# A change to a kernel

A Trainium2 kernel in raw Bass. Each change is traced through the code before it is run; then its result is given, and at the end why.

## The inputs

From the reference program:

~~~python
D_MODEL = 2048
BATCH = 1
SEQ = 256
DEPTH = 1
GRID_W = 64
CTX_LEN = 256
EPS = 1e-6
RWKV_HEADS = 16
RWKV_HEAD = 64
RWKV_DIM = RWKV_HEADS * RWKV_HEAD
DECAY_LORA = 96
AAA_LORA = 96
GATE_LORA = 256
N_DIR = 2
DECAY_SCALE = math.exp(-0.5)
LNX_EPS = 64e-5
MLA_HEADS = 16
Q_LORA = 512
KV_LORA = 512
QK_NOPE = 128
QK_ROPE = 64
V_HEAD = 128
ROPE_THETA = 10000.0
ATTN_SCALE = (QK_NOPE + QK_ROPE) ** -0.5
Q_BLOCK = 128
D_FF = 5632
CONV_W = 3
N_BRANCH = 2
RWKV_IN = 3 * RWKV_DIM + N_DIR * DECAY_LORA + N_DIR * AAA_LORA + GATE_LORA
MLA_IN = Q_LORA + KV_LORA + QK_ROPE
GATE_IN = N_BRANCH * D_MODEL
D_IN = RWKV_IN + MLA_IN + GATE_IN
RWKV_SPLITS = [RWKV_DIM, 2 * RWKV_DIM, 3 * RWKV_DIM,
               3 * RWKV_DIM + N_DIR * DECAY_LORA,
               3 * RWKV_DIM + N_DIR * (DECAY_LORA + AAA_LORA)]
DEPTH_2 = 2
D_POOL = D_MODEL // 2
D_ATTN = D_MODEL // 2
D_MIX = D_POOL + D_ATTN
POOL_WINDOWS = (2, 4, 8, 16)
N_POOL_GROUPS = len(POOL_WINDOWS)
O_POOL_V = 0
def setup_inputs(seed=0):
    out = dict(first_inputs(seed))
    for name, value in second_inputs(seed + 1).items():
        if name != "x":
            out[name + "_2"] = value
    return out
def setup_inputs(seed=0):
    import zlib
    import numpy as np
    out = dict(_drawn_inputs(seed))
    spreads = {}
    factors = {'norm_mix_pre': 4.66,
     'norm_mix_post': 8.0,
     'norm_ffn_pre': 6.715,
     'norm_ffn_post': 8.0,
     'rwkv_k_k': 46.211,
     'rwkv_k_a': 6.018,
     'rwkv_lnx_w': 38.494,
     'rwkv_lnx_b': 37.079,
     'mla_q_norm': 8.0,
     'mla_kv_norm': 8.0,
     'gate_b': 8.0,
     'ffn_conv_b': 8.0,
     'norm_w_2': 4.159,
     'pool_scale_2': 6.495,
     'q_norm_w_2': 8.0,
     'k_norm_w_2': 8.0,
     'lambda_q1_2': 3.711,
     'lambda_k1_2': 23.709,
     'lambda_k2_2': 7.969,
     'subln_w_2': 42.324}
    for name, (base, spread) in spreads.items():
        noise = np.random.default_rng([zlib.crc32(name.encode()), seed]).standard_normal(out[name].shape)
        drawn = base * np.exp(spread * noise) if base else spread * noise
        out[name] = __import__('jax').numpy.asarray(drawn.astype(out[name].dtype))
    for name, factor in factors.items():
        out[name] = (out[name] * factor).astype(out[name].dtype)
    return out
~~~

## The kernel

This version passes the check below. Parts that the changes do not touch are left out, as marked.

~~~python
from contextlib import ExitStack
import numpy as np
import concourse.bass as bass
from concourse import mybir
F32 = mybir.dt.float32
F32R = mybir.dt.float32r
ACT = mybir.ActivationFunctionType
ALU = mybir.AluOpType
AX = mybir.AxisListType
P = 128
D = 2048
DC = D // P
TOK = 256
T2 = 2 * TOK
N = 512
EPS = 1e-6
RW = 1024
LORA = 96
MLA0 = 3 * RW + 4 * LORA + 256
GATE0 = MLA0 + 512 + 512 + 64
ATTN_SCALE = (128 + 64) ** -0.5
DECAY_SCALE = float(np.exp(-0.5))
LNX_EPS = 64e-5
CH = 64
FF = 5632
DIFF_SCALE = 64 ** -0.5
LAM_INIT = [0.8 - 0.6 * float(np.exp(-0.3 * l)) for l in range(2)]
POOL_WINDOWS = (2, 4, 8, 16)
# ... lines 29 to 35 stand in the diff
PHASES = [("ckv", 1, 16, 4, 3), ("kpe", 1, 16, 1, 0), ("cq", 1, 16, 4, 3), ("mla", 8, 8, 7, 7),
          ("kv", 4, 16, 4, 3), ("r", 2, 16, 4, 3), ("lora", 1, 16, 4, 3), ("gl", 1, 16, 2, 1),
          ("rwkv", 8, 0, 0, 0), ("gate", 8, 16, 4, 3), ("rproj", 4, 8, 4, 3), ("mproj", 4, 16, 4, 3),
          ("wout", 4, 16, 4, 3), ("ffn0", 1, 32, 8, 6), ("ffn", 10, 48, 8, 18), ("ffn1", 1, 16, 0, 12)]
for _l in range(2):
    PHASES += [(f"poolv{_l}", 2, 16, 4, 3), (f"qkva{_l}", 1, 48, 12, 9), (f"poolg{_l}", 2, 16, 4, 3),
               (f"qkvb{_l}", 1, 48, 12, 9), (f"attng{_l}", 2, 16, 4, 3), (f"out{_l}", 4, 16, 4, 3)]
def _bases():
    chunk, block, done = {}, {}, {}
    c = b = d = 0
    for name, n, nc_, nb, nd in PHASES:
        chunk[name], block[name], done[name] = c, b, d
        c, b, d = c + n * nc_, b + n * nb, d + n * nd
# ... lines 49 to 61 stand in the diff
RED_FFN = [(RED_LATE - RED_MID) * (i + 1) // 10 - (RED_LATE - RED_MID) * i // 10 for i in range(10)]
VEC = [("b_ada", 96), ("mix_pre", 16), ("mix_post", 16), ("ffn_pre", 16), ("ffn_post", 16), ("gate_b", 32),
       ("conv_w0", 44), ("conv_w1", 44), ("conv_w2", 44), ("conv_b", 44), ("q_norm", 4), ("kv_norm", 4),
       ("mu", 30), ("b_ada_2", 96), ("norm_2", 32), ("pool_scale", 16), ("qn_2", 2), ("kn_2", 2),
       ("subln", 2), ("lambda", 8)]
VOFF, _o = {}, 0
for _n, _w in VEC:
    VOFF[_n] = _o
    _o += _w
VCOLS = _o
CONST = [("ident", 128), ("ones", 128), ("bones", 128), ("bmean", 128), ("eps", 2), ("one", 1),
         ("rot", 128), ("cos", 256), ("sin", 256), ("masks", 18 * 64), ("restart", 512), ("eye64", 64),
         ("invcnt", 1024), ("hsel", 2)]
COFF, _o = {}, 0
for _n, _w in CONST:
    COFF[_n] = _o
    _o += _w
CCOLS = _o
# ... lines 80 to 129 left out
def head_constants():
    c = np.zeros((P, HCOLS), np.float32)
    half, row = np.arange(P) // 64, np.arange(P) % 32
    for i, n in enumerate("qk"):
# ... lines 134 to 138 left out
def at(labels, label, it=0, base=0):
    return base + it * len(labels) + labels.index(label) + 1
def red_tile(n):
    if n < RED_OWN:
        return n
    return RED_OWN + (n - RED_OWN) // 2 if n < RED_BOTH else RED_OWN + (RED_BOTH - RED_OWN) // 2 + n - RED_BOTH
def red_first(m):
    return next(n for n in range(RED_ALL) if red_tile(n) == m)
class Own:
    def __init__(self, eng, sem):
        self.eng, self.sem, self.n = eng, sem, 0
    def then(self, ins):
        ins.then_inc(self.sem, 1)
        self.n += 1
        self.eng.wait_ge(self.sem, self.n)
def build(nc, A, out):
    ctx = ExitStack()
    with ctx:
        def sem(name):
            return ctx.enter_context(nc.semaphore(name))
        SBUF0 = 16512
        def sb(name, shape, kb, dt=F32):
            return nc.alloc_sbuf_tensor_at(name, shape, dt, offset=SBUF0 + int(kb * 1024))
        psum = ctx.enter_context(nc.psum_tensor("psum", [P, 8, 512], F32))
        PS = [psum[:, i, :] for i in range(8)]
# ... lines 164 to 170 stand in the diff
        ada_sb = sb("ada_sb", [P, 256], 40)
        sc = sb("sc", [P, DC, 32], 43)
        con = sb("con", [P, CCOLS], 45)
        vec = sb("vec", [P, VCOLS], 64.75)
        mod1 = sb("mod1", [P, 96, 2], 67)
        mod2 = sb("mod2", [P, 96, 2], 67.75)
        gain = sb("gain", [P, DC, 2], 68.5)
        cT = sb("cT", [P, 2, DC, 2], 68.75)
        mu_keep = sb("mu_keep", [P, 30], 69)
        mu_half = sb("mu_half", [P, 30], 69.125)
        lam = sb("lam", [P, 6], 69.25)
        smx = sb("smx", [P, 16], 69.375)
        spare = sb("spare", [P, 1], 69.625)
        D0 = 70
        hhi = sb("hhi", [P, 2, DC, TOK], D0 + 0, F32R)
        hlo = sb("hlo", [P, 2, DC, TOK], D0 + 32, F32R)
        xT = sb("xT", [P, DC, T2], D0 + 96)
# ... lines 188 to 218 left out
        cond_l = sb("cond_l", [P, 2, D], D0 + 121.75)
# ... lines 220 to 301 left out
        v2 = sb("v2", [P, 4, N], D0 + 112)
        pr = sb("pr", [P, 3, 2, T2], D0 + 120)
        red_a = [sb(f"red_a{i}", [P, HALF], D0 + 112 + 4 * i) for i in range(2)]
# ... lines 305 to 307 left out
        cond_c = sb("cond_c", [P, D], D0 + 88)
        junk_1 = sb("junk_1", [P, HALF], 60.5)
# ... lines 310 to 341 left out
        ada_in = [sem(f"ada_in{i}") for i in range(ADA_RAW)]
        ada_hin = [sem(f"ada_hin{i}") for i in range(8)]
        ada_used = sem("ada_used")
# ... lines 345 to 350 left out
        red_done = sem("red_done")
# ... lines 352 to 355 left out
        cond_in3 = sem("cond_in3")
# ... lines 357 to 409 left out
        s_lo = sem("s_lo")
# ... lines 411 to 444 left out
        def units_at(l, k, step):
            return [u for u, first in enumerate(STARTS[l]) if first + LAG[l][step] == k]
# ... lines 447 to 480 left out
        cond_keep = nc.dram_tensor("cond_keep", (P, 2, D), F32, kind="Internal").ap()
# ... lines 482 to 484 left out
        def _(sp):
# ... lines 486 to 494 left out
            def cols(w, col, n=N, r0=0):
# ... lines 496 to 499 left out
            def ada_group(g):
                col = (g + 4) % ADA_HEAD * N
                for kh in range(8):
                    n = 8 * g + kh
                    if n >= 8:
                        sp.wait_ge(ada_used, n - 7)
                    sp.dma_start(ada_head[:, kh, :, :], A["w_ada"][256 * kh:256 * kh + 256, col:col + N].rearrange("(a p) n -> p a n", p=P)).then_inc(ada_hin[kh], 16)
            for g in range(4):
                ada_group(g)
            for r0, r1, g in ((0, 2, 4), (2, 4, 5), (4, 6, 6), (6, 8, 7)):
                seg(cols(w_in, MLA0 + 512, N, r0), C0["ckv"], 2 * r0, 2 * (r1 - r0))
# ... lines 511 to 514 left out
            with sp.Fori(0, 8) as it:
                cu, cq_ = sp.snap(it * N), sp.snap(it * 384)
                seg(cols(A["w_ukv"], cu), C0["mla"] + it * 8, 0, 4)
                seg(cols(A["w_uq"], cq_, 384), C0["mla"] + it * 8, 4, 4)
            with sp.Fori(0, 4) as it:
                col = sp.snap(it * N + RW)
                seg(cols(w_in, col), C0["kv"] + it * 16, 0, 16)
            with sp.Fori(0, 2) as it:
                col = sp.snap(it * N)
# ... lines 524 to 526 left out
            with sp.Fori(0, 8) as it:
                col = sp.snap(it * N + GATE0)
                seg(cols(w_in, col), C0["gate"] + it * 16, 0, 16)
            for name, w in (("rproj", "w_rwkv_proj"), ("mproj", "w_mla_proj"), ("wout", "w_out")):
                n = 8 if name == "rproj" else 16
                with sp.Fori(0, 4) as it:
                    col = sp.snap(it * N)
                    seg(cols(A[w], col), C0[name] + it * n, 0, n)
            def down(row0, row1, c0, lc0):
                for n in range(4):
                    seg(lambda r: A["w_down"][bass.ds((row0, row1)[r], 256), n * N:n * N + N].rearrange("(a p) n -> p a n", p=P),
# ... lines 538 to 540 left out
            with sp.Fori(0, 10) as it:
                c = C0["ffn"] + it * 48
                col, r0, r1 = sp.snap(it * N + N), sp.snap(it * N), sp.snap(it * N + 256)
# ... lines 544 to 546 left out
            down(10 * N, 10 * N + 256, C0["ffn1"], 0)
            for l in range(2):
                w = A["w_in_2"][l]
                def pairs(name, col0):
                    with sp.Fori(0, 2) as it:
                        col = sp.snap(it * N + col0)
                        seg(cols(w, col), C0[f"{name}{l}"] + it * 16, 0, 16)
                def heads(it):
                    for i, col in enumerate((2048, 3072, 4096)):
                        seg(cols(w, it * N + col), C0[f"qkv{'ab'[it]}{l}"], 16 * i, 16)
# ... lines 557 to 561 left out
                with sp.Fori(0, 4) as it:
                    col = sp.snap(it * N)
                    seg(cols(A["w_out_2"][l], col), C0[f"out{l}"] + it * 16, 0, 16)
            for k0, k1 in ((0, 4), (4, 8), (8, 12), (12, 13), (13, 14), (14, 15), (15, 16)):
                sp.wait_ge(blk_free, B0["out1"] + k1)
                sp.dma_start(out[:, k0:k1, :], xall[:, k0:k1, TOK:T2]).then_inc(out_st, 16)
            sp.wait_ge(out_st, 7 * 16)
        @block.gpsimd
        def _(pool):
            for i in range(4):
                pool.dma_start(xT[:, 4 * i:4 * i + 4, :], A["xT"][:, 4 * i:4 * i + 4, :]).then_inc(xT_in[i], 16)
            def reduce_own(m0, m1):
                for m in range(m0, min(m1, RED_OWN)):
                    if m >= 3:
                        pool.wait_ge(red_done, m - 2)
                    pool.dma_start(red_own[m % 3][:, :], A["w_adaT"][m // 2 * P:m // 2 * P + P, m % 2 * HALF:m % 2 * HALF + HALF]).then_inc(own_in[m % 3], 16)
            def reduce_in(n0, n1, bufs=red_raw):
                for m in range(red_tile(n0 - 1) + 1, red_tile(n1 - 1) + 1):
                    pool.wait_ge(red_done, red_first(max(m - 1, RED_OWN)))
                    pool.dma_start(bufs[m % 2][:, :], A["w_adaT"][m // 2 * P:m // 2 * P + P, m % 2 * HALF:m % 2 * HALF + HALF]).then_inc(red_in[m % 2], 16)
# ... lines 582 to 588 stand in the diff
            pool.wait_ge(mla_dve, 8 * len(MLA_DVE))
            pool.dma_start(o_keep, oT[:, :, :]).then_inc(o_saved, 16)
            pool.dma_start(cond_e[:, 0:2, :], A["cond"][:, 0:2, :]).then_inc(cond_in, 16)
            pool.sem_inc(sh_free, 1)
            reduce_own(0, 2)
            n_red = 2
            pool.wait_ge(o_saved, 16)
            pool.dma_start(cond_e[:, 2, :], A["cond"][:, 2, :]).then_inc(cond_in, 16)
            base = 0
            for p_, n in enumerate((RED_KV, RED_KV, RED_KV, RED_R, RED_R, RED_LORA)):
                for m in range(4):
                    if p_:
                        reduce_own(n_red, base + (2 * m + 1) * n // 16 + 3)
                        n_red = base + (2 * m + 1) * n // 16 + 3
                    pool.wait_ge(sh_done, p_ * 4 + m + 2)
                    if p_ < 4:
# ... lines 605 to 610 stand in the diff
                if p_ == 0:
                    pool.wait_ge(cond_ready, 3)
                    pool.dma_start(cond_keep, cond_e[:, 1:3, :]).then_inc(cond_st, 16)
                base += n
                last = base + 3
                reduce_own(n_red, last)
                n_red = last
            pool.wait_ge(cond_st, 16)
            pool.wait_ge(sh_done, 29)
            def keys_in(k0, r0):
                pool.dma_start(k_t[:, :], rkv[bass.ds(k0, 1), :, :].rearrange("o p t -> p (o t)")).then_inc(rw_in, 16)
                pool.dma_start(pv[:, 0:7], A["pvec"][bass.ds(r0, 1), :, :].rearrange("o p t -> p (o t)")).then_inc(rw_in, 16)
            def lora_in(f0):
                pool.dma_start(lw2[0:LORA, 0:2, :], A["w2"][:, :, bass.ds(f0, P)]).then_inc(rw_in, 16)
                pool.dma_start(lw2[0:LORA, 2:4, :], A["a2"][:, :, bass.ds(f0, P)]).then_inc(rw_in, 16)
            def receptance_in(r0):
                pool.dma_start(r_t[:, :], rkv[bass.ds(r0, 1), :, TOK:T2].rearrange("o p t -> p (o t)")).then_inc(rw_in, 16)
# ... lines 628 to 633 left out
            pool.wait_ge(red_done, RED_EARLY)
            for c in range(ADA_RAW):
                ada_half("w_ada", ADA_HEAD * N, 0, 0, c)
            def pair(it, snap, last):
                f0, r0, v1 = snap(it * P), snap(it), snap(it + 17)
                f1, r1, k1 = snap(it * P + P), snap(it + 1), snap(it + 9)
                col, next_ = snap(it * N + ADA_HEAD * N), snap(it * N + ADA_HEAD * N + N)
# ... lines 641 to 651 left out
                for kh in range(ADA_RAW, 8):
                    ada_half("w_ada", col, it, 0, kh)
                if not last:
                    for kh in range(ADA_RAW):
                        ada_half("w_ada", next_, it + 1, 0, kh)
            with pool.Fori(0, 7) as it:
                pair(it, pool.snap, False)
            pair(7, int, True)
            pool.wait_ge(rw_dve, len(FIRST_DVE) + 8 * len(RW_DVE))
            pool.dma_start(pv2[:, :], A["pvec2"][8, :, :]).then_inc(rw_in2, 16)
            pool.wait_ge(rw_in, 9 * 5 * 16)
            pool.wait_ge(v_in, 8 * 16)
            pool.wait_ge(rw_in2, 8 * 2 * 16 + 16)
            pool.wait_ge(rw_dve, RW_END)
            pool.wait_ge(s_lo, 4)
            pool.dma_start(cond_l[:, :, :], cond_keep).then_inc(cond_in2, 16)
            pool.wait_ge(ada_used, 8 * (ADA_HEAD + 8 * ADA_PAIR))
            pool.wait_ge(w_used, C0["gate"] + 8)
# ... lines 670 to 681 stand in the diff
            pool.dma_start(hcon[:, :], A["hconsts"]).then_inc(hcon_in, 16)
            pool.wait_ge(hcon_in, 16)
            pool.wait_ge(crow_in, 16)
            for l in range(2):
                if l == 0:
                    pool.wait_ge(x1_done, 2 * DC)
                else:
                    pool.wait_ge(blk_free, B0["poolv1"])
                pool.dma_start(x2_keep[:, :, l * TOK:T2], xall[:, :, l * TOK:T2]).then_inc(x2_saved, 16)
                pool.wait_ge(x2_saved, 16 * l + 16)
                pool.wait_ge(n_lo, (3 + l) * DC + 8)
                pool.dma_start(pw[:, :, :, :], A["pool_w"][l].rearrange("g (k p) n -> p g k n", p=P)).then_inc(pw_in, 16)
                pool.wait_ge(pw_in, 16 * l + 16)
                if l == 0:
                    pool.dma_start(cond_a[:, :, :], cond_keep).then_inc(cond_in3, 16)
                    reduce_in(RED_LATE, RED_TURN, red_a)
                    pool.wait_ge(cond_in3, 16)
                    pool.wait_ge(at_dve[0], len(AT_DVE[0]))
                    pool.wait_ge(red_done, RED_TURN)
# ... lines 701 to 714 stand in the diff
                        pool.dma_start(xall[:, 8 * i:8 * i + 8, TOK:T2], x2_keep[:, 8 * i:8 * i + 8, TOK:T2]).then_inc(x2_in, 16)
                        pool.wait_ge(x2_in, 32 + 16 * i)
        @block.tensor
        def _(pe):
            def ada_mm(kh, src):
                for kk in range(2):
                    for nh in range(2):
                        t = 32 * (2 * kk + nh)
                        mm = pe.matmul(PS[4][t:t + 32, 0:256], sc[:, 2 * kh + kk, :], src[:, kk, nh * 256:nh * 256 + 256],
                                       start=(kh == 0), stop=(kh == 7), tile_position=(0, t))
# ... lines 725 to 731 stand in the diff
            def ada_final(g):
                pe.wait_ge(ada_out, g + 1)
                for m in range(2):
                    mm = pe.transpose(PS[4][:, 256 + m * P:256 + m * P + P], ada_sb[:, m * P:m * P + P], ident)
                mm.then_inc(ada_fin, 1)
            def seg(c0, lc0, nch, b0, nblk, product, each=True, ready=None, between=None, parts=None, back=0):
                for k in range(nch):
                    slot = (lc0 + k) % HL
                    pe.wait_ge(w_lo, c0 + lc0 + k + 1)
                    if ready is not None:
                        pe.wait_ge(n_lo, ready + k + 1)
                    if parts and k % parts[1] == 0:
                        pe.wait_ge(s_lo, parts[0] + k // parts[1] + 1)
                    for m in range(nblk):
                        if k == 0 and callable(each):
                            each(m)
                        elif k == 0 and each:
                            pe.wait_ge(blk_free, b0 + m - 3 - back)
                        pairs, dst, first = product(m, k, slot)
                        for i, (l, r) in enumerate(pairs):
# ... lines 752 to 801 left out
            pe.wait_ge(mod_ready, ADA_HEAD)
# ... lines 803 to 933 left out
            for it in range(8):
# ... lines 935 to 944 left out
                def from_keys(d):
# ... lines 946 to 948 left out
                    for b in range(2):
                        for i, l in enumerate((b_s[d], k_s[d])):
# ... lines 951 to 960 left out
                def level_b(d, l):
                    if l > 1:
                        act_at(f"X{d}{l - 1}")
                    elif d == 1:
# ... lines 965 to 1119 left out
                for i in range(1, 7):
# ... lines 1121 to 1129 left out
                    if i == 6:
                        ada_final(it + ADA_HEAD)
# ... lines 1132 to 1328 left out
        def _(act):
            own = Own(act, act_own)
            def hi(c0, lcs, width=N):
# ... lines 1332 to 1338 left out
            def ada_take(g):
                act.wait_ge(ada_used, g * 8 + 8)
# ... lines 1341 to 1360 left out
            def shifted_split(T, buf, shift, dst, after, width=N, then=None):
                for k in range(DC):
# ... lines 1363 to 1378 left out
                    if k >= 2:
                        hi(after, [LA + k - 2], width if LA + k - 2 >= 16 else N)
# ... lines 1381 to 1435 left out
            for it in range(8):
# ... lines 1437 to 1451 left out
                for m, dst in enumerate((k_sb[it % 2][:, 0, :], k_sb[it % 2][:, 1, :], v_sb[it % 2][:, 0:2, :], v_sb[it % 2][:, 2:4, :])):
# ... lines 1453 to 1467 left out
                for m, dst in enumerate((qn[it % 2][:, 0, :], qn[it % 2][:, 1, :], qraw[:, :])):
# ... lines 1469 to 1480 left out
            for it in range(4):
# ... lines 1482 to 1494 left out
                elif it == 1:
# ... lines 1496 to 1565 left out
            for it in range(8):
# ... lines 1567 to 1635 left out
                ada_take(it + ADA_HEAD)
# ... lines 1637 to 1642 left out
            for half, dst in enumerate((g_rwkv, g_mla)):
# ... lines 1644 to 1678 left out
            for it in range(4):
                c = C0["wout"] + it * 16
                if it == 0:
# ... lines 1682 to 1685 left out
                    act.wait_ge(s_lo, 4 + 8 + 4)
# ... lines 1687 to 1760 left out
            def out_square(q):
# ... lines 1762 to 1764 left out
                elif q >= 2:
                    act.wait_ge(n_add, A0[X3] + max(1, q - 2))
                act.activation(nsq6[:, q % 2, :], xall[:, q, :], ACT.Square).then_inc(n_sq, 1)
            for l in range(2):
# ... lines 1769 to 1791 left out
                def heads(it):
# ... lines 1793 to 1798 left out
                                act.wait_ge(at_pe[l], at(AT_PE[l], f"n{n - 4}", it))
                            done(act.activation(sq2[:, n % 4, ts], qk[:, n, ts], ACT.Square))
                    for i in range(3):
                        if i < 2:
                            hi(c, range(16 * i + LA, 16 * i + 16 + LA))
                            if it == 0 and i == 0:
                                act.wait_ge(pw_mm, 4 * l + 4)
                        else:
                            if l:
                                act.wait_ge(at_dve[l], at(AT_DVE[l], "z", it))
                            elif it:
                                act.wait_ge(red_done, RED_BOTH)
                            squares(range(4))
                            hi(c, range(32 + LA, 41))
                            squares((4, 5))
                            hi(c, range(41, 45))
                            squares((6, 7))
                            hi(c, range(45, 48))
# ... lines 1817 to 1824 stand in the diff
                            dst = qk[:, 4 * i + m, ts] if i < 2 else v2[:, m, :]
                            act.activation(dst, PS[m][:, 0:dst.shape[1]], ACT.Copy).then_inc(blk_free, 1)
                        if l == 0 and it == 0 and i == 0:
                            act.wait_ge(lam_mm, 1)
                            act.activation(lam[:, 0:4], PS[7][:, 256:260], ACT.Exp).then_inc(lam_e, 1)
                def turned(it, k):
                    for u in units_at(l, k, 3):
                        if last_of(l, u):
                            h = units[u][0]
                            act.wait_ge(at_pe[l], at(AT_PE[l], f"PV{u}", it))
                            act.activation(mix[:, it * 4 + 8 + h, t0:T2], PS[7][:, t0:T2], ACT.Copy)
                            done(act.activation(qk[:, h, t0:T2], PS[7][:, t0:T2], ACT.Square))
                    for u in units_at(l, k, 2):
                        nk = 2 if units[u][1] < 2 else 4
                        act.wait_ge(at_pe[l], at(AT_PE[l], f"T{u}", it))
                        done(act.activation(aTs[:, u % 2, 0:nk, :], PS[6][:, 0:nk * P].rearrange("p (k q) -> p k q", q=P), ACT.Copy))
                def attention(it, k):
                    for u in units_at(l, k, 0):
# ... lines 1843 to 1884 left out
                if l == 0:
                    act.wait_ge(s_lo, 24)
# ... lines 1887 to 1899 left out
        def _(dve):
            own = Own(dve, dve_own)
            def lo(c0, lcs, width=N):
# ... lines 1903 to 1906 left out
            def reduced(n, cond, junk, raw_=red_raw):
                m = red_tile(n)
                j, b, half = n - red_first(m), m // 2 - RED_OWN // 2, slice(m % 2 * HALF, m % 2 * HALF + HALF)
                mod, b, bias = (mod2, b, V("b_ada_2", b)) if b >= 0 else (mod1, 96 + b, V("b_ada", 96 + b))
                if n < RED_OWN:
                    dve.wait_ge(own_in[m % 3], 16 * (m // 3) + 16)
                else:
                    dve.wait_ge(red_in[m % 2], 16 * ((m - RED_OWN) // 2) + 16)
                before = max(n - len(junk) + 1, red_first(m - 1) + j + 1 if m % 2 else 0)
                if before > 0:
                    dve.wait_ge(red_done, before)
                acc = mod[:, b, j:j + 1]
                dve.tensor_tensor_reduce(junk[n % len(junk)], (red_own[m % 3] if n < RED_OWN else raw_[m % 2])[:, :], cond[j][:, half], 1.0,
                                         acc if m % 2 else bias, ALU.mult, ALU.add, acc).then_inc(red_done, 1)
            both_of = lambda buf: [buf[:, 0, :], buf[:, 1, :]]
# ... lines 1922 to 1945 left out
            def modulated(T, src, buf, rs, hi_of, lo_of, after, width=N, first=None):
# ... lines 1947 to 2080 left out
            def lo_reduced(c, conds, junk, n, skip=0, width=N, after=N, shifts=None):
                for i in range(skip, 16):
# ... lines 2083 to 2085 left out
                    for _ in range((i - skip + 1) * n // (16 - skip) - (i - skip) * n // (16 - skip)):
                        reduced(lo_reduced.n, conds, both_of(junk))
                        lo_reduced.n += 1
            lo_reduced.n = 0
            for it in range(4):
# ... lines 2091 to 2109 left out
                if it:
                    lo_reduced(c, [cond_e[:, 0, :]], junk_e, RED_KV, 4 if it == 1 else 0, shifts=(lambda m: kv_shift(it - 1, m)) if it > 1 else None)
            for it in range(2):
                lo_reduced(C0["r"] + it * 16, [cond_e[:, 0, :]], junk_e, RED_R, shifts=lambda m: r_shift(0, m) if it else kv_shift(3, m))
            lo_reduced(C0["lora"], [cond_e[:, 0, :]], junk_e, RED_LORA, after=256, shifts=lambda m: r_shift(1, m))
            c = C0["gl"]
            for i in range(16):
                lo(c, (LA + i,), N if LA + i >= 16 else 256)
# ... lines 2118 to 2122 left out
            assert lo_reduced.n == RED_EARLY
# ... lines 2124 to 2183 left out
            def inverse_step(then, d, i):
                if i == 0:
                    then(TT(hb(aT[d]), two(2 * d, 256), mask4(M_STRICT + 1 - d), ALU.mult))
                elif i == 1:
                    then(TT(hb(xinv[d]), two(2 * d, 0), mask4(M_FIRST + d), ALU.mult))
                elif i == 2:
                    then(TT(aT[d][:, :, :], aT[d][:, :, :], eye8, ALU.add))
                elif i == 3:
# ... lines 2192 to 2219 left out
            for it in range(8):
# ... lines 2221 to 2258 left out
                def ada(j):
                    ada_bias(it + ADA_HEAD + j, mod1, "b_ada", it * 4 + 4 * ADA_HEAD + 4 * j)
# ... lines 2261 to 2307 left out
            def split_lo(src, hi_, lo_, g, n=4):
# ... lines 2309 to 2311 left out
                TT(lo_[:, s, :], src[:, s, :], hi_[:, s, :].bitcast(F32), ALU.subtract).then_inc(s_lo, 1)
            def block_done(c_end, d0, m, nblk):
                if m < nblk - 1:
                    dve.wait_ge(blk_done, d0 + m + 1)
                else:
                    dve.wait_ge(w_used, c_end)
            lo(C0["gate"], (7,))
            for g in range(4):
                split_lo(y_all[:, 1:9, :], yhi, ylo, g, 2)
                lo(C0["gate"], (8 + 2 * g, 9 + 2 * g))
            lo(C0["gate"], range(16, 16 + LA))
            for it in range(1, 8):
                if it == 1:
                    lo(C0["gate"] + 16, range(LA, LA + 5))
                    dve.wait_ge(cond_in2, 16)
                lo_reduced(C0["gate"] + it * 16, both_of(cond_l), junk_l, RED_GATE, 5 if it == 1 else 0)
            dve.wait_ge(blk_free, B0["rproj"])
            for it in range(4):
                c = C0["rproj"] + it * 8
# ... lines 2331 to 2336 stand in the diff
                    block_done(c + 8, D1["rproj"] + it * 3, m, 4)
                    n = bass.ds(it * 4 + m, 1)
                    TT(mrg[:, n, :], PS[it % 2 * 4 + m][:, 0:TOK].unsqueeze(1), g_rwkv[:, n, :], ALU.mult).then_inc(blk_free, 1)
            dve.wait_ge(blk_free, B0["mproj"])
            for it in range(4):
                c = C0["mproj"] + it * 16
                lo(c, range(LA, 8))
                if it:
# ... lines 2345 to 2351 stand in the diff
                for m in range(4):
                    block_done(c + 16, D1["mproj"] + it * 3, m, 4)
                    n = bass.ds(it * 4 + m, 1)
                    TT(g_mla[:, n, :], PS[it % 2 * 4 + m][:, 0:TOK].unsqueeze(1), g_mla[:, n, :], ALU.mult).then_inc(blk_free, 1)
                    dve.wait_ge(blk_free, B0["mproj"] + it * 4 + m + 1)
                    t = TT(mrg[:, n, :], mrg[:, n, :], g_mla[:, n, :], ALU.add)
                    if m < 3:
                        own.then(t)
                t.then_inc(mg_done, 1)
            lo(C0["wout"], (3, 4, 5))
            split_lo(mrg, mhi, mlo, 3)
            dve.wait_ge(s_lo, ns[0])
            for it in range(4):
                lo_reduced(C0["wout"] + it * 16, both_of(cond_l), junk_l, RED_WOUT, 0 if it else 3)
            assert lo_reduced.n == RED_MID
            for m in range(4):
                dve.wait_ge(n_sq, Q0[WO] + 4 + m)
                TS(wo[:, 12 + m, :], PS[m][:, 0:TOK], 1.0, None, ALU.mult).then_inc(blk_free, 1)
# ... lines 2370 to 2382 left out
            dve.wait_ge(mod_ready, ADA_HEAD + 8 * ADA_PAIR)
# ... lines 2384 to 2422 left out
            def lo_ffn(c, lc0, n):
                for i in range(4):
                    lo(c, range(lc0 + 4 * i + LA, lc0 + 4 * i + 4 + LA))
                    for _ in range((i + 1) * n // 3 - i * n // 3 if i < 3 else 0):
                        reduced(lo_reduced.n, both_of(cond_l), both_of(junk_l))
                        lo_reduced.n += 1
            for it in range(10):
                c, d0 = C0["ffn"] + it * 48, D1["ffn"] + it * 18
                lo_ffn(c, 0, RED_FFN[it] // 2)
                conv(B0["ffn"] + it * 8, it + 1, c, lambda: add_up(c, 16, d0 + 3, 0))
                down(c, 16, d0 + 3, 1)
                dve.wait_ge(dn_free, it * 16 + 16)
                lo_ffn(c, 32, RED_FFN[it] - RED_FFN[it] // 2)
                gated(c + 48, d0 + 15, it + 1)
            for n in range(4):
                lo(C0["ffn1"], range(4 * n + LA, 4 * n + 2 + LA))
                if n:
                    dve.wait_ge(n_sq, Q0[YF] + n)
                    own.then(TT(nsqy[:, n - 1, 0:2, :], nsqy[:, n - 1, 0:2, :], nsqy[:, n - 1, 2:4, :], ALU.add))
                    TT(nsqy[:, n - 1, 0, :], nsqy[:, n - 1, 0, :], nsqy[:, n - 1, 1, :], ALU.add).then_inc(yf_add, 1)
                lo(C0["ffn1"], range(4 * n + 2 + LA, 4 * n + 4 + LA))
                add_up(C0["ffn1"], 0, D1["ffn1"], n)
            dve.wait_ge(dn_free, 176)
            residual(YF, lambda k: xall[:, k, TOK:T2], yffn, 80, "ffn_post", None)
            assert lo_reduced.n == RED_LATE
# ... lines 2448 to 2454 stand in the diff
                    norm_scale(X2, nrs6[:, TOK:T2], 2)
                else:
                    norm_scale(X3, nrs6[:, :])
                modulated(T2, lambda k: xall[:, k, :], nap6, nrs6, lambda k: hhi[:, :, k, :], lambda k: hlo[:, :, k, :], C0[f"poolv{l}"])
                if l == 0:
                    own.then(TT(lam[:, 0:4].rearrange("p (a b) -> p a b", b=1), V("lambda", 0, 8).rearrange("p (a b) -> p a b", b=2)[:, :, 0:1],
                                V("lambda", 0, 8).rearrange("p (a b) -> p a b", b=2)[:, :, 1:2], ALU.mult))
                    for i in range(2):
                        t = TS(sub2[:, i:i + 1], V("subln", i), 1.0 - LAM_INIT[i], None, ALU.mult)
                        if i == 0:
                            own.then(t)
                    t.then_inc(lam_pr, 1)
                T = T2 if l == 0 else TOK
                t0 = T2 - T
                units = UNITS[l]
                dve.wait_ge(n_lo, (3 + l) * DC + 8)
                dve.wait_ge(x2_saved, 16 * l + 16)
# ... lines 2472 to 2488 left out
                        dve.wait_ge(pw_mm, 4 * l + 2)
                    TT(pl[:, m, 0:T].rearrange("p (s t) -> p s t", t=TOK), sw[:, 1 - cur, sq_, 16:16 + TOK], x_[:, :, 16:16 + TOK], ALU.subtract).then_inc(pl_done, 1)
                    dve.wait_ge(pl_done, n + 1)
                def pooled(it, g):
                    dve.wait_ge(pw_mm, 4 * l + it * 2 + g + 1)
                    for j in range(2):
                        k = it * 4 + g * 2 + j
                        TS(mix[:, k, t0:T2], PS[5 + j][:, 0:T], V("pool_scale", 8 * l + k), None, ALU.mult).then_inc(pm_done, 1)
                def pool_steps(it, i):
                    if i in (0, 3, 6, 9):
                        window(it, i // 3)
                    if i in (8, 14):
                        pooled(it, (8, 14).index(i))
                def done(ins, label, it):
                    ins.then_inc(at_dve[l], 1)
                    dve.wait_ge(at_dve[l], at(AT_DVE[l], label, it))
                def late(n):
# ... lines 2506 to 2519 stand in the diff
                            dve.wait_ge(at_act[l], at(AT_ACT[l], f"sq{b}", it))
                            dve.wait_ge(at_pe[l], at(AT_PE[l], f"r{b // 2}", it))
# ... lines 2522 to 2529 stand in the diff
                            pool_steps(1, i)
                        late((i + 1) * late_n[0] // 16 - i * late_n[0] // 16)
                    if it == 0:
                        for i in range(2):
                            t = TS(rotw[:, i, :], rot, V(("qn_2", "kn_2")[i], l), None, ALU.mult)
                        t.then_inc(rotw_ok, 1)
                    if l:
                        done(dve.memset(sq2[:, :, 0:TOK], 0.0), "z", it)
                    for i in range(16):
                        lo(c, (16 + LA + i,))
                        late((i + 1) * late_n[1] // 16 - i * late_n[1] // 16)
                    if l == 0 and it == 0:
                        dve.wait_ge(lam_e, 1)
                        for i in range(2):
                            own.then(TT(lam[:, 4 + i:5 + i], lam[:, 2 * i:2 * i + 1], lam[:, 2 * i + 1:2 * i + 2], ALU.subtract))
                            own.then(TS(lam[:, 4 + i:5 + i], lam[:, 4 + i:5 + i], LAM_INIT[i], None, ALU.add))
                    for i in range(32 + LA, 45):
                        lo(c, (i,))
                        late(late_n[2] // 10)
# ... lines 2549 to 2590 left out
                def gates(name, it):
# ... lines 2592 to 2596 left out
                    for k in range(32):
# ... lines 2598 to 2602 left out
                        if k == 17:
                            gated(0)
                        if it == 1 and k == 31:
                            ns[0] += 1
                            dve.wait_ge(s_hi, ns[0])
                            TT(mixlo0[:, :, t0:T2], mix[:, 0:2, t0:T2], mixhi0[:, :, t0:T2].bitcast(F32), ALU.subtract).then_inc(s_lo, 1)
                    gated(1)
                lo(C0[f"poolv{l}"], range(LA + 14, 16 + LA))
                for i in range(16):
                    lo(C0[f"poolv{l}"] + 16, (LA + i,))
                    pool_steps(0, i)
                    if l == 0 and i == 8:
                        dve.wait_ge(cond_in3, 16)
                    if l == 0 and i >= 8:
                        late(RED_VALUES // 8)
                heads(0)
                dve.wait_ge(pm_done, 8 * l + 8)
                gates("poolg", 0)
# ... lines 2621 to 2634 stand in the diff
                                add_square(X3, q, nsq6, nacc6[:, :])
                    if it == 0 or l and it == 2:
                        dve.wait_ge(x2_in, 16 * l + 16 + 8 * it)
                    for m in range(4):
                        block_done(c + 16, D1[f"out{l}"] + it * 3, m, 4)
                        n = bass.ds(it * 4 + m, 1)
                        gate = lambda j: mod2[:, bass.ds(it * 4 + 48 * l + 32 + m, 1), j:j + 1].rearrange("p a b -> p (a b)")
                        if l == 0:
                            own.then(STT(xall[:, n, 0:TOK], PS[m][:, 0:TOK].unsqueeze(1), gate(1), xall[:, n, 0:TOK], ALU.mult, ALU.add))
                        STT(xall[:, n, TOK:T2], PS[m][:, T - TOK:T].unsqueeze(1), gate(0), xall[:, n, TOK:T2], ALU.mult, ALU.add).then_inc(blk_free, 1)
                if l == 0:
                    for it in range(4):
                        out_add(it, LA)
                else:
                    for it in range(3):
                        out_add(it, LA)
                    out_add(3, 0)
                dve.wait_ge(blk_free, B0[f"out{l}"] + 16)
def layout(x):
# ... lines 2654 to 2686 left out
    return {"consts": constants(), "hconsts": head_constants(), "vec": vec, "pvec": pvec, "pvec2": pvec2, "cT": cT, "xT": feature_major(np.concatenate([x["ctx"][0], x["x"][0]], 0)), "ctx_2T": feature_major(x["ctx_2"][0]),
# ... lines 2688 to 2691 left out
            "w_adaT": np.ascontiguousarray(np.concatenate([x["w_ada"][0][:, 16 * N:], w_ada_2], 1).T), "cond": cond, "w_in_2": x["w_in_2"], "pool_w": x["pool_w_2"], "w_out_2": x["w_out_2"]}
# ... lines 2693 to 2702 left out
~~~

## The check

Each version is built for the chip and then run in the instruction-level simulator with its race detector on. The run must end, and the outputs must be finite and agree with the reference within bounds. A version can fail by a data race, a semaphore race, a deadlock, NaN or inf, wrong values, a read of memory that it has not written, or a refusal by the build. The simulator fills memory that was never written with NaN and refuses most reads of bytes that still belong to an earlier tile.

## Change 1, to the kernel above

~~~diff
--- before.py
+++ after.py
@@ -29,7 +29,7 @@
 RAW = 4
 HL = 4
 LA = 3
-ADA_RAW = 2
+ADA_RAW = 3
 ADA_HEAD = 8
 ADA_PAIR = 1
 HALF = D // 2
@@ -49,13 +49,13 @@
     return chunk, block, done
 C0, B0, D1 = _bases()
 RED_FIRST = 8
-RED_KV, RED_R, RED_LORA, RED_GATE, RED_MPROJ, RED_WOUT = 16, 3, 10, 7, 4, 8
+RED_KV, RED_R, RED_LORA, RED_GATE, RED_RPROJ, RED_MPROJ, RED_WOUT = 15, 3, 13, 7, 1, 5, 8
 RED_EARLY = 3 * RED_KV + 2 * RED_R + RED_LORA
-RED_PROJ = RED_EARLY + 7 * RED_GATE + 4 * RED_MPROJ
+RED_PROJ = RED_EARLY + 7 * RED_GATE + 4 * RED_RPROJ + 4 * RED_MPROJ
 RED_MID = RED_PROJ + 4 * RED_WOUT
 RED_OWN, RED_BOTH = 64, 64 + 320
 RED_ALL = RED_BOTH + 32
-RED_VALUES, RED_A, RED_B, RED_C = 8, (10, 20, 10), (21, 21, 0), (2, 20, 10)
+RED_VALUES, RED_A, RED_B, RED_C = 8, (12, 22, 10), (21, 21, 0), (0, 11, 11, 10)
 RED_TURN = RED_BOTH - sum(RED_B)
 RED_LATE = RED_TURN - sum(RED_A) - RED_VALUES
 assert RED_EARLY == RED_OWN and sum(RED_C) == RED_ALL - RED_BOTH
@@ -164,7 +164,7 @@
         raw = sb("raw", [P, RAW, 2, N], 0)
         whi = sb("whi", [P, HL, N], 16, F32R)
         wlo = sb("wlo", [P, HL, N], 24, F32R)
-        ada_raw = [sb(f"ada_raw{i}", [P, 2, N], kb) for i, kb in enumerate((32, 36))]
+        ada_raw = [sb(f"ada_raw{i}", [P, 2, N], kb) for i, kb in enumerate((32, 36, 60.5))]
         red_raw = [sb(f"red_raw{i}", [P, HALF], 32 + 4 * i) for i in range(2)]
         red_own = [sb(f"red_own{i}", [P, HALF], kb) for i, kb in enumerate((32, 36, 60.5))]
         ada_head = sb("ada_head", [P, 8, 2, N], 70 + 64)
@@ -582,7 +582,8 @@
             def ada_half(w, col, it, j, kh):
                 c = 8 * j + kh
                 if not isinstance(it, int) or it > 0 or c >= ADA_RAW:
-                    pool.wait_ge(ada_used, 8 * ADA_PAIR * it + c - ADA_RAW + 1 + 8 * ADA_HEAD)
+                    before = c - ADA_RAW if c >= ADA_RAW else next(k for k in range(7, 0, -1) if k % ADA_RAW == c) - 8
+                    pool.wait_ge(ada_used, 8 * it + before + 1 + 8 * ADA_HEAD)
                 if not isinstance(it, int):
                     pool.sem_inc(pool_gate, 1)
                 pool.dma_start(ada_raw[c % ADA_RAW][:, :, :], A[w][256 * kh:256 * kh + 256, bass.ds(col, N)].rearrange("(a p) n -> p a n", p=P)).then_inc(ada_in[c % ADA_RAW], 16)
@@ -605,6 +606,8 @@
                         pool.dma_start(rkv[p_ * 4 + 8 + m, :, :], sh_out[:, m, :]).then_inc(sh_st[m], 16)
                     else:
                         pool.dma_start(rkv[p_ * 4 - 16 + m, :, TOK:T2], sh_out[:, m, 0:TOK]).then_inc(sh_st[m], 16)
+                reduce_own(n_red, base + n)
+                n_red = max(n_red, base + n)
                 for m in range(4):
                     pool.wait_ge(sh_st[m], p_ * 16 + 16)
                 pool.sem_inc(sh_free, 1)
@@ -670,12 +673,13 @@
             reduce_in(RED_EARLY, RED_EARLY + 4 + 2 * RED_GATE)
             pool.wait_ge(cond_in2, 16)
             pool.dma_start(oT[:, :, :], o_keep).then_inc(o_in, 16)
-            reduce_in(RED_EARLY + 4 + 2 * RED_GATE, RED_EARLY + 7 * RED_GATE + 4)
+            reduce_in(RED_EARLY + 4 + 2 * RED_GATE, RED_EARLY + 7 * RED_GATE + 3)
             pool.wait_ge(o_in, 16)
+            reduce_in(RED_EARLY + 7 * RED_GATE + 3, RED_EARLY + 7 * RED_GATE + 6)
             pool.wait_ge(s_lo, 4 + 8)
             pool.dma_start(x1[:, :, :], A["xT"][:, :, TOK:T2]).then_inc(x1_in, 16)
             pool.wait_ge(x1_in, 16)
-            reduce_in(RED_EARLY + 7 * RED_GATE + 4, RED_LATE)
+            reduce_in(RED_EARLY + 7 * RED_GATE + 6, RED_LATE)
             pool.wait_ge(u_lo, 44)
             pool.wait_ge(red_done, RED_LATE)
             pool.dma_start(xall[:, :, 0:TOK], A["ctx_2T"]).then_inc(crow_in, 16)
@@ -701,14 +705,14 @@
                     pool.dma_start(cond_b[:, :], cond_keep[:, 0, :]).then_inc(cond_in3, 16)
                     reduce_in(RED_TURN, RED_BOTH, red_b)
                     pool.wait_ge(cond_in3, 32)
-                else:
-                    pool.dma_start(cond_c[:, :], cond_keep[:, 0, :]).then_inc(cond_in3, 16)
-                    reduce_in(RED_BOTH, RED_ALL, red_a)
-                    pool.wait_ge(cond_in3, 48)
                 pool.wait_ge(at_dve[l], 2 * len(AT_DVE[l]))
                 if l == 0:
                     pool.dma_start(xall[:, :, :], x2_keep).then_inc(x2_in, 16)
                     pool.wait_ge(x2_in, 16)
+                    pool.wait_ge(s_lo, 24)
+                    pool.dma_start(cond_c[:, :], cond_keep[:, 0, :]).then_inc(cond_in3, 16)
+                    reduce_in(RED_BOTH, RED_ALL)
+                    pool.wait_ge(cond_in3, 48)
                 else:
                     for i in range(2):
                         pool.wait_ge(w_used, C0["out1"] + 16 * i)
@@ -725,7 +729,7 @@
                 mm.then_inc(ada_used, 1)
             def ada_half(it, j, kh):
                 c = 8 * j + kh
-                pe.wait_ge(ada_in[c % ADA_RAW], (it * 8 * ADA_PAIR // ADA_RAW + c // ADA_RAW + 1) * 16)
+                pe.wait_ge(ada_in[c % ADA_RAW], (it * len(range(c % ADA_RAW, 8, ADA_RAW)) + c // ADA_RAW + 1) * 16)
                 if kh == 0:
                     pe.wait_ge(mod_ready, it * ADA_PAIR + ADA_HEAD + j)
                 ada_mm(kh, ada_raw[c % ADA_RAW])
@@ -1817,8 +1821,8 @@
                             act.wait_ge(at_pe[l], at(AT_PE[l], "n7", it))
                             done(act.activation(rs2[:, :], PS[5][:, :], ACT.Sqrt, bias=C("eps", 0, 1), scale=1.0 / 64))
                             hi(c, range(48, 48 + LA))
-                        if it == 0 and i == 2:
-                            act.wait_ge(red_done, (RED_TURN, RED_ALL)[l])
+                        if l == 0 and it == 0 and i == 2:
+                            act.wait_ge(red_done, RED_TURN)
                         for m in range(4):
                             block_done(c + 16 * i + 16, d0 + 3 * i, m, 4)
                             ts = slice(t0 if i == 0 else 0, T2)
@@ -2331,6 +2335,9 @@
                 for j in range(2):
                     lo(c, range(LA + 4 * j, LA + 4 * j + 4))
                     split_lo(oT, ohi, olo, (2 * it + j + 6) % 8, 2)
+                    if j:
+                        reduced(lo_reduced.n, both_of(cond_l), [junk_1[:, :]])
+                        lo_reduced.n += 1
                 if it == 0:
                     dve.wait_ge(s_lo, ns[0])
                 for m in range(4):
@@ -2345,7 +2352,7 @@
                     split_lo(mrg, mhi, mlo, it - 1)
                 for i in range(8, 16):
                     lo(c, (i,))
-                    if i % 2:
+                    if i % 2 or i == 8:
                         reduced(lo_reduced.n, both_of(cond_l), [junk_1[:, :]])
                         lo_reduced.n += 1
                 lo(c, range(16, 16 + LA))
@@ -2448,7 +2455,7 @@
             dve.wait_ge(red_done, RED_LATE)
             for l in range(2):
                 if l == 1:
-                    dve.wait_ge(red_done, RED_BOTH)
+                    dve.wait_ge(red_done, RED_ALL)
                 gains(mod2, 48 * l + 16, V("norm_2", 16 * l, 16))
                 if l == 0:
                     norm_scale(X2, nrs6[:, 0:TOK])
@@ -2506,14 +2513,12 @@
                     for _ in range(n):
                         if lo_reduced.n < RED_TURN:
                             reduced(lo_reduced.n, both_of(cond_a), [junk_1[:, :]], red_a)
-                        elif lo_reduced.n < RED_BOTH:
+                        else:
                             reduced(lo_reduced.n, [cond_b[:, :], cond_a[:, 1, :]], [junk_1[:, :]], red_b)
-                        else:
-                            reduced(lo_reduced.n, [cond_c[:, :]], [junk_1[:, :]], red_a)
                         lo_reduced.n += 1
                 def heads(it):
                     c = C0[f"qkv{'ab'[it]}{l}"]
-                    late_n = (RED_A, RED_B)[it] if l == 0 else (RED_C, (0, 0, 0))[it]
+                    late_n = (RED_A, RED_B)[it] if l == 0 else (0, 0, 0)
                     def ropes(bs):
                         for b in bs:
                             g = V("qn_2" if b < 4 else "kn_2", l)
@@ -2522,8 +2527,8 @@
                             own.then(STT(rope2[:, 0, :], qk[:, b, TOK:T2], g, cos, ALU.mult, ALU.mult))
                             own.then(TT(rope2[:, 1, :], PS[(4, 6, 7, 4)[b // 2]][:, b % 2 * TOK:b % 2 * TOK + TOK], sin, ALU.mult))
                             done(TT(qk[:, b, TOK:T2], rope2[:, 0, :], rope2[:, 1, :], ALU.add), f"t{b}", it)
-                    if l != it:
-                        dve.wait_ge(cond_in3, 32 + 16 * l)
+                    if l == 0 and it:
+                        dve.wait_ge(cond_in3, 32)
                     for i in range(16):
                         lo(c, (LA + i,))
                         if it == 0:
@@ -2621,14 +2626,17 @@
                 heads(1)
                 gates("attng", 1)
                 dve.wait_ge(sg_done, 16 * l + 16)
-                if l:
-                    dve.wait_ge(red_done, RED_ALL)
                 def out_add(it, ahead):
                     c = C0[f"out{l}"] + it * 16
+                    if l == 0 and it == 1:
+                        dve.wait_ge(cond_in3, 48)
                     for i in range(13 + ahead):
                         if it == 0 and i % 2 == 0 and i < 14:
                             split_lo(mix[:, :, t0:T2], mixhi[:, :, t0:T2], mixlo[:, :, t0:T2], i // 2 + 1, 2)
                         lo(c, (LA + i,))
+                        for _ in range((i + 1) * RED_C[it] // 16 - i * RED_C[it] // 16 if l == 0 else 0):
+                            reduced(lo_reduced.n, [cond_c[:, :]], [junk_1[:, :]])
+                            lo_reduced.n += 1
                         if l == 0 and it and i in (4, 7, 10, 13):
                             q = 4 * it - 5 + (i - 1) // 3
                             if q:
~~~

### Trace

1. Hunks in order.
 - `ADA_RAW` 2→3.
 - Reduction counts: `RED_KV` 15, `RED_LORA` 13, new `RED_RPROJ` 1, `RED_MPROJ` 5, new `RED_A`, and `RED_C` now has four entries.
 - `ada_raw` gets a third buffer at 60.5.
 - Pool `ada_half` gets a new reuse wait on `ada_used`.
 - Pool shift loop: `reduce_own(n_red, base + n)` before the `sh_st` waits and `sh_free`.
 - Pool: bounds of `reduce_in` around `o_in`, `x1_in`.
 - Pool head part: `cond_c` and tiles of `RED_BOTH..RED_ALL` move from l=1 to the end of l=0, into `red_raw`.
 - PE `ada_half`: new `ada_in` count.
 - ACT: the wait on `RED_ALL` before `v2` at l=1 goes.
 - DVE: one reduction per rproj trip and a fifth per mproj trip, both with `junk_1`.
 - DVE: `RED_ALL` waited at the start of l=1; `late` and `heads` lose the `cond_c` case; `out_add` of l=0 reduces with `cond_c`.

2. Counts. `RED_EARLY` = 45+6+13 = 64 = `RED_OWN`. `RED_PROJ` = 64+49+4+20 = 137, `RED_MID` = 169, `RED_TURN` = 342, `RED_LATE` = 342-44-8 = 290, and `RED_FFN` sums to 121. `RED_C` sums to 32 = 416-384. In mproj, `i % 2 or i == 8` over 8..15 gives 8, 9, 11, 13, 15: five. In rproj `if j` gives one. `late_n` of (12, 22, 10) gives 12+22+10, since 35..44 is ten trips of one. In `out_add` of l=0 every trip has 13+3 = 16 steps, so the quotient differences sum to 0, 11, 11, 10. The asserts hold.

3. Space for `ada_raw[2]`. `CCOLS` = 3909, or 15636 bytes, so `con` ends at about 60.27. The buffer takes 60.5..64.5, below `vec` at 64.75. It shares bytes with `red_own[2]` and `junk_1`. Before its first DMA stands `pool.wait_ge(red_done, RED_EARLY)`, so all 64 own reductions have read their tiles. The first `junk_1` write is now in rproj; DVE gets there through `red_in`, whose DMAs follow `pool.wait_ge(ada_used, 8 * (ADA_HEAD + 8 * ADA_PAIR))`. The PE reads are finished. Closed.

4. Does the slot rotation hold with 8 not divisible by 3? Slots: {0,3,6}, {1,4,7}, {2,5}. For c≥3, `before` = c-3. For c=0 the `next` gives 6, so the wait is 8·it-1+64, which is use 6 of the trip before. For c=1: 7, wait 8·it+64. For c=2: 5, wait 8·it-2+64. All exact. PE: trip 1, c=2 waits (1·2+0+1)·16 = 48, the third DMA on `ada_in[2]`. Trip 7, c=7 waits (21+2+1)·16 = 384, the 24th on slot 1. Issue per loop trip is 5+3 = 8, so `ada_half` still raises `pool_gate` by eight. No two DMAs on one semaphore overlap, as reuse follows consumption. `sem(...) for i in range(ADA_RAW)` makes the third semaphore. Closed.

5. Can the earlier `reduce_own(n_red, base + n)` hold `sh_free` back for ever? p_=0: tiles 2..14, the last waiting for `red_done` ≥ 12. These reductions are in kv trip 1, whose chunks at i=15 reach chunk 18 and need only chunk 14 used. Then `last` = 18, tile 17 waits for 15. p_=1, m=1: up to 20, tile 19 waits for 17; m=3: up to 24, tile 23 waits for 21 = 15+105//16. After m=3 up to 30, tile 29 waits for 27. Those come in the second half of the same phase. p_=3, n=3: n_red = 49 exceeds base+n = 48, the range is empty and `max` keeps 49. p_=5: n_red = 59, tiles 59..63, the last waits for 61. The body of the shift calls is left out; the inner counts (2m+1)n//16 put shift m after that many reductions, so the remaining ones of the phase need no later `sh_free`. No cycle on the printed lines.

6. Pool around `o_in`. Tiles 64..72, then 73..89 (last wait `red_first(88)` = 112, within gate's 113). After `o_in`: tiles 90, 91, waiting for 114 and 116. Rproj reaches 114, 115, 116, 117; its last, n=116, is in tile 90, already issued at 114. `s_lo` ≥ 12 is met by the split before that reduction. Then x1, then tile 92 waits for 118; n=120 in mproj needs it, and pool depends on nothing later. Tiles 92..176 end with n=289. 290-64 is even, so tile 177 starts cleanly in `red_a`; 342-64 is even too. Closed.

7. New reductions on DVE. `junk` of length one gives `before` = n, so each waits for every previous `red_done`; the accumulator read after the first half is covered by that wait as well. `cond_l` was waited for in gate trip 1 (`cond_in2`). Operands are all SBUF, as before.

8. The move into l=0's out. Tiles 224..255 go to `red_raw[m % 2]`, and the DVE call leaves `raw_` at its default `red_raw`: the same buffers. Tile 224 waits for 382, tile 225 for 384, tile 255 for 414. Pool order: `at_dve`, `xall` reload, `s_lo` 24, `cond_c`, tiles. `s_lo` = 4+8+4+8 = 24 is completed in `out_add(0)`, which has zero reductions; DVE waits `cond_in3` 48 at trip 1. No cycle. `red_a` would have met the reloaded `xall` if they share bytes; `red_raw` avoids that. Mod2 written: tile 224 gives b = 112-32 = 80, up to 95, column 0; l=0's gate reads 32..47. Disjoint.

9. What lives at 32..40 and at D0+88..96 then? The addresses of `pw`, `mix`, `nsq6` and `hcon` are in left-out lines. `pw` is 4·2·256 floats, 8 KiB. Its last l=0 reads precede `pm_done`, `mix` and thus `s_lo` 24; its l=1 DMA waits `n_lo`, after DVE's `RED_ALL` wait. If `mix` lies under `cond_c`, `s_lo` 24 covers the split reads, and l=1 writes follow `RED_ALL`. `nsq6` is written by ACT after its own `s_lo` 24; an overlap with `cond_c` cannot be seen. This stays the open place.

10. ACT's removed wait at l=1. It also ordered `v2` after the `x2_saved` store through the red tiles. ACT still has `act.wait_ge(pw_mm, 4 * l + 4)` at it=0, i=0; `pw` was loaded after `x2_saved` 32, and `pl_done` follows DVE's `x2_saved` wait. `v2` at i=2 comes later, and block_done orders the modulated reads. `red_a` is no longer used at l=1. The removed waits on `cond_in3` 48 in `heads` and on `RED_ALL` before `out_add` are replaced by the ones in l=0's out and at l=1's start. Closed.

11. Weighing: the rotation, tile and semaphore counts all close. The riskiest new access is the `cond_c` and `red_raw` DMA during l=0's out phase, closed on the printed lines by `pool.wait_ge(s_lo, 24)` and at l=1 by `dve.wait_ge(red_done, RED_ALL)`; a hidden alias is the residual risk. The forecast is a pass.

Verdict before the run: it passes the check (chance of passing: 79 in 100).

### Result

The version passed the check. It also gave the right result on a Trainium2 chip.

## Why change 1 passed

A near version read memory that it had not written, or went out of bounds:

~~~text
RuntimeError: Attempt to read data for sbuf tensor red_a0_221 (id: 178) accessed memory that's potentially conflicting with
  - xall_208 (line 161, 
~~~

From that version to this one:

~~~diff
--- before.py
+++ after.py
@@ -56,5 +56,5 @@
 RED_OWN, RED_BOTH = 64, 64 + 320
 RED_ALL = RED_BOTH + 32
-RED_VALUES, RED_A, RED_B, RED_C = 8, (13, 22, 10), (21, 21, 0), (0, 11, 11, 10)
+RED_VALUES, RED_A, RED_B, RED_C = 8, (12, 22, 10), (21, 21, 0), (0, 11, 11, 10)
 RED_TURN = RED_BOTH - sum(RED_B)
 RED_LATE = RED_TURN - sum(RED_A) - RED_VALUES
~~~

`RED_A` sets where the reduction tiles change buffer. From `RED_OWN` = 64 up to `RED_BOTH` = 384, `red_tile` puts two reductions in each tile; outside that range each reduction has its own tile. Pool loads up to `RED_LATE` into `red_raw`, then calls `reduce_in(RED_LATE, RED_TURN, red_a)`, which starts at `red_tile(n0 - 1) + 1`. The boundary must therefore fall between tiles, so `RED_LATE - RED_OWN` must be even. That rule comes from the code.

Here `RED_LATE` = 342 - 44 - 8 = 290, and 226 is even. Reductions 288 and 289 share tile 176, both read it from `red_raw[0]`, and `red_a` starts at tile 177.

With `RED_A` = (13, 22, 10) the near version has `RED_LATE` = 289. Reduction 288 reads tile 176 from `red_raw[0]`. Reduction 289, the second on that tile, falls to `late`, which passes `red_a` and reads `red_a[0]`. Pool never loaded tile 176 there. The DVE wait on `red_in[0]`, 16 * 56 + 16 = 912, is already met by the `red_raw` load, so it does not stop the read. This is the message's read of `red_a0_221` over bytes last owned by `xall_208`. The `asserts` printed do not test parity. The message names the buffers but not the reduction; the index comes from the count.

The trace in hindsight. The forecast was right. Step 6 decided it: "290-64 is even, so tile 177 starts cleanly in `red_a`; 342-64 is even too". The near version breaks the first of these two conditions; `RED_TURN` stays 342 in it. The last step ranked the `cond_c` and `red_raw` DMA as the riskiest, while the near run shows the parity of `RED_LATE` to be a live risk. Step 8 left open whether `red_a` and `xall` share bytes; the message settles that `red_a0` does. Step 9 rested on left-out addresses of `pw`, `mix` and `nsq6`, and step 5 on left-out shift code. The pass shows no failure there in this run.

To carry over. When reduction counts are retuned and two reductions share a loaded tile, recompute each boundary where the buffer changes and check that it does not split a tile. A semaphore count met by a load into the other buffer will not catch it.
